# A change to a kernel

A Trainium2 kernel in Tile. Each change is traced through the code before it is run; then its result is given, and at the end why.

## The inputs

From the reference program:

~~~python
D_MODEL = 2048
BATCH = 1
SEQ = 1024
DEPTH = 1
D_MIX = D_MODEL
CONV_K = 4
S5_WIDTH = D_MIX // 4
S5_GROUP = 16
S5_NGROUPS = S5_WIDTH // S5_GROUP
S5_STATE = 64
S5_DT_MIN = 1e-3
S5_DT_MAX = 1e-1
ML_HEADS = 4
ML_DV = 192
ML_DQK = ML_DV // 2
ML_WIDTH = ML_HEADS * ML_DV
ML_QK_DIM = ML_HEADS * ML_DQK
ML_CHUNK = 64
SSD_WIDTH = D_MIX - S5_WIDTH - ML_WIDTH
SSD_HEADDIM = 64
SSD_HEADS = SSD_WIDTH // SSD_HEADDIM
SSD_GROUPS = 4
SSD_RATIO = SSD_HEADS // SSD_GROUPS
SSD_STATE = 128
SSD_CHUNK = 128
SSD_CONV_DIM = SSD_WIDTH + 2 * SSD_GROUPS * SSD_STATE
SSD_DT_MIN = 1e-3
SSD_DT_MAX = 1e-1
IN_SIZES = (S5_WIDTH, S5_WIDTH,
            2 * ML_QK_DIM, ML_WIDTH,
            ML_HEADS, ML_HEADS, ML_WIDTH,
            ML_WIDTH,
            SSD_CONV_DIM, SSD_HEADS, SSD_WIDTH)
N_IN = sum(IN_SIZES)
DEEPNORM_ALPHA = (2.0 * DEPTH) ** 0.25
DEEPNORM_BETA = (8.0 * DEPTH) ** -0.25
EPS = 1e-5
kernel_name = 'hybrid_s5_mlstm_ssd_parallel_heads'
~~~

The reference program's inputs, by name, type and shape:

~~~text
x: float32 [1, 1024, 2048]
w_in: float32 [1, 2048, 6676]
w_out: float32 [1, 2048, 2048]
ln_g: float32 [1, 2048]
ln_b: float32 [1, 2048]
s5_lambda_re: float32 [1, 32, 64]
s5_lambda_im: float32 [1, 32, 64]
s5_log_step: float32 [1, 32]
s5_b_re: float32 [1, 32, 64, 16]
s5_b_im: float32 [1, 32, 64, 16]
s5_c_re: float32 [1, 32, 16, 64]
s5_c_im: float32 [1, 32, 16, 64]
s5_d: float32 [1, 512]
s5_w_glu: float32 [1, 512, 512]
s5_b_glu: float32 [1, 512]
ml_conv_w: float32 [1, 4, 768]
ml_conv_b: float32 [1, 768]
ml_i_bias: float32 [1, 4]
ml_f_bias: float32 [1, 4]
ml_norm_g: float32 [1, 768]
ssd_conv_w: float32 [1, 4, 1792]
ssd_conv_b: float32 [1, 1792]
ssd_dt_bias: float32 [1, 12]
ssd_a_log: float32 [1, 12]
ssd_d: float32 [1, 12]
ssd_norm_g: float32 [1, 768]
~~~

## The kernel

This version passes the check below. Parts that the changes do not touch are left out, as marked.

~~~python
from contextlib import ExitStack, nullcontext
import concourse.bass as bass
import concourse.tile as tile
from concourse import mybir
from concourse.masks import make_identity
from concourse._compat import with_exitstack
F32 = mybir.dt.float32
F32R = mybir.dt.float32r
BF16 = mybir.dt.bfloat16
I32 = mybir.dt.int32
AF = mybir.ActivationFunctionType
ALU = mybir.AluOpType
PSUM = bass.MemoryType.PSUM
DRAM = bass.MemoryType.DRAM
P = 128
L = 1024
D = 2048
HT = 512
NK = 16
EPS = 1e-5
ALPHA = 2.0 ** 0.25
QSC = 96.0 ** -0.5
NEG = -1.0e30
NWARM = 8
NGB, NRB, NZ = 22, 7, 21
NGH, NRH = 27, 3
_W = dict(ssd_conv_w=56, ssd_conv_b=14, ml_conv_w=24, ml_conv_b=6, ssd_d=6, ssd_norm_g=6, ml_norm_g=6, s5_b_glu=4, s5_lre=32, s5_lim=32, s5_lst=32)
_COLS, NCOL = {}, 0
# ... lines 29 to 32 left out
def hybrid_trunk(ctx: ExitStack, tc: tile.TileContext, a: dict, out: bass.AP, dbg=None):
    nc = tc.nc
    pe, act, dve, pool, sync = nc.tensor, nc.scalar, nc.vector, nc.gpsimd, nc.sync
    cp = ctx.enter_context(tc.tile_pool(name="cp", bufs=1))
    xp = ctx.enter_context(tc.tile_pool(name="xp", bufs=8))
    wp = ctx.enter_context(tc.tile_pool(name="wp", bufs=3))
    pj = ctx.enter_context(tc.tile_pool(name="pj", bufs=4, space=PSUM))
    mx = ctx.enter_context(tc.tile_pool(name="mx", bufs=4, space=PSUM))
    dr = ctx.enter_context(tc.tile_pool(name="dr", bufs=1, space=DRAM))
    if dbg is not None:
        mixT = dbg
    else:
        mixT = dr.tile([D, L], F32, name="mixT", tag="mixT")
    def gt(name, shape=(P, HT), dtype=F32):
        return gp.tile(list(shape), dtype, name=name, tag="g")
    def pm(name):
        return mx.tile([P, HT], F32, name=name, tag="mx")
    ident = cp.tile([P, P], F32, name="ident")
    make_identity(nc, ident)
    tri = cp.tile([P, P], F32, name="tri")
    pool.memset(tri, 1.0)
    pool.affine_select(out=tri, in_=tri, pattern=[[1, P]], compare_op=ALU.is_ge, fill=0.0, base=0, channel_multiplier=-1)
    low = cp.tile([P, P], F32, name="low")
    pool.memset(low, 0.0)
    pool.affine_select(out=low, in_=low, pattern=[[1, P]], compare_op=ALU.is_ge, fill=NEG, base=0, channel_multiplier=-1)
    def causal(t):
        pool.affine_select(out=t, in_=t, pattern=[[0, 4], [1, P]], compare_op=ALU.is_ge, fill=0.0, base=0, channel_multiplier=-1)
    ones = cp.tile([P, P], F32, name="ones")
    pool.memset(ones, 1.0 / 768.0)
    sgn = cp.tile([P, 1], F32, name="sgn")
    pool.memset(sgn[0:64], 1.0)
    pool.memset(sgn[64:128], -1.0)
    cols = cp.tile([P, NCOL], F32, name="cols")
    def col(nm, shape=None):
        o, w = _COLS[nm]
        v = cols[:, o:o + w]
        return v if shape is None else v.rearrange("p (x y) -> p x y", x=shape)
    gbias = cp.tile([P, 20], F32, name="gbias")
    Gs = cp.tile([P, 2, 4, 20], F32, name="Gs")
    nega = cp.tile([P, 12], F32, name="nega")
# ... lines 73 to 76 left out
    def late_constants():
        sync.dma_start(out=cols, in_=a["cols"])
        sync.dma_start(out=gbias, in_=a["gate_bias"].partition_broadcast(P))
        sync.dma_start(out=nega, in_=a["ssd_a_log"].partition_broadcast(P))
        yield
        act.activation(out=nega, in_=nega, func=AF.Exp)
        dve.tensor_scalar_mul(nega, nega, -1.0)
        yield
    halo_s = cp.tile([P, 14, 3], F32, name="halo_s")
    halo_q = cp.tile([P, 6, 3], F32, name="halo_q")
    pool.memset(halo_s, 0.0)
    pool.memset(halo_q, 0.0)
    mcar = cp.tile([4, 1], F32, name="mcar")
    pool.memset(mcar, 0.0)
    rho = cp.tile([P, 32], F32, name="rho")
    rowd = [dr.tile([20, HT], F32, name=f"rowd{h}", tag=f"rowd{h}") for h in range(2)]
    def spread(h, row, nm, np_=P):
        t = gt(nm, (np_, HT))
        sync.dma_start(out=t, in_=rowd[h][row].partition_broadcast(np_))
        return t
    s5d = {}
    for nm in ("R", "O", "T"):
        s5d[nm] = dr.tile([8, P, HT], F32, name="s5" + nm, tag="s5" + nm)
    s5d["K"] = dr.tile([240, HT], F32, name="s5K", tag="s5K")
    og = dr.tile([L, 768], F32, name="og", tag="og")
    zg = dr.tile([L, 768], F32, name="zg", tag="zg")
    szd = dr.tile([768, L], F32, name="szd", tag="szd")
    vd = dr.tile([L, 768], F32, name="vd", tag="vd")
    s5d["u"] = dr.tile([L, HT], F32, name="s5u", tag="s5u")
    s5d["z"] = dr.tile([HT, L], F32, name="s5z", tag="s5z")
    class Background:
        def __init__(self):
            self.q, self.acc = [], 0.0
        def add(self, gen, rate=1.0):
            self.q.append((gen, rate))
        def tick(self):
            if not self.q:
                return
            self.acc += self.q[0][1]
            while self.acc >= 1.0 and self.q:
                self.acc -= 1.0
                if next(self.q[0][0], self) is self:
                    self.q.pop(0)
        def finish(self, gen):
            while any(g is gen for g, _ in self.q):
                for _ in self.q[0][0]:
                    pass
                self.q.pop(0)
        def drain(self):
            for g, _ in self.q:
                for _ in g:
                    pass
            self.q, self.acc = [], 0.0
    bg = Background()
    def split(raw, th, tl):
        act.copy(out=th, in_=raw)
        dve.tensor_sub(out=tl, in0=raw, in1=th.bitcast(F32))
    class Tokens:
        def __init__(self, src, nm, early=False):
            self.src, self.nm, self.h, self.l, self.early = src, nm, [], [], early
        def load(self, kk):
            assert kk == len(self.h)
            if self.early:
                self.load_early(kk)
                return
            r = rw.tile([P, 2, HT], F32, name=f"{self.nm}r{kk}", tag="wr")
            sync.dma_start(out=r, in_=self.src(kk))
            th = xp.tile([P, 2, HT], F32R, name=f"{self.nm}h{kk}", tag="xh")
            tl = xp.tile([P, 2, HT], F32R, name=f"{self.nm}l{kk}", tag="xl")
            split(r, th, tl)
            self.h.append(th)
            self.l.append(tl)
        def load_early(self, kk):
            th = xp.tile([P, 2, HT], F32R, name=f"{self.nm}h{kk}", tag="xh")
            tl = xp.tile([P, 2, HT], F32R, name=f"{self.nm}l{kk}", tag="xl")
            if kk == 0:
                W.begin()
            for i in range(2):
                r = gt(f"{self.nm}r{kk}{i}")
                sync.dma_start(out=r, in_=self.src(kk)[:, i])
                split(r, th[:, i], tl[:, i])
                if kk == 0:
                    W.piece(i)
            self.h.append(th)
            self.l.append(tl)
    def raw(src, shape, n):
        r = rw.tile(list(shape), F32, name=n, tag="wr")
        sync.dma_start(out=r, in_=src)
        return r
    class Chain:
        def __init__(self, src, shape, n):
            self.shape, self.n, self.c = shape, n, 0
            self.r = raw(src, shape, n + "r")
        def mix(self, src, op, rev=False, keep=None):
            q = raw(src, self.shape, f"{self.n}q{self.c}")
            self.c += 1
            i0, i1 = (q, self.r) if rev else (self.r, q)
            dve.tensor_tensor(out=self.r, in0=i0, in1=i1, op=op)
            if keep is not None:
                sync.dma_start(out=keep, in_=self.r)
    class Weights:
        def __init__(self):
            self.plan, self.ready, self.at, self.spare, self.chains = [], [], 0, set(), {}
        def emit(self):
            if self.at in self.spare:
                (src, shape), n = self.plan[self.at], f"w{self.at}"
                self.at += 1
                r = raw(src, shape, n + "r")
                th, tl = ([gt(f"{n}{x}{i}", dtype=F32R) for i in range(2)] for x in "hl")
                for i in range(2):
                    split(r[:, i], th[i], tl[i])
                self.ready.append((th, tl))
                return
            (src, shape, *more), n = self.plan[self.at], f"w{self.at}"
            before, after, key = more or ((), (), 0)
            if src is not None:
                self.chains[key] = Chain(src, shape, n)
            chain = self.chains[key]
            for m in before:
                chain.mix(*m)
            th, tl = self.parts()
            split(chain.r, th, tl)
            for m in after:
                chain.mix(*m)
            self.ready.append((th, tl))
        def parts(self):
            shape, n = list(self.plan[self.at][1]), f"w{self.at}"
            self.at += 1
            return wp.tile(shape, F32R, name=n + "h", tag="wh"), wp.tile(shape, F32R, name=n + "l", tag="wl")
        def begin(self):
            src, shape = self.plan[self.at]
            r = rw.tile(list(shape), F32, name=f"w{self.at}r", tag="wr")
            self.first = src, (r, *self.parts())
            self.ready.append(self.first[1][1:])
        def piece(self, i):
            src, (r, th, tl) = self.first
            sync.dma_start(out=r[:, i], in_=src[:, i])
            split(r[:, i], th[:, i], tl[:, i])
        def next(self, ahead=True):
            if not self.ready:
                self.emit()
            t = self.ready.pop(0)
            if ahead and not self.ready and self.at < len(self.plan):
                self.emit()
            return t
    W = Weights()
    def plan_c(t):
        W.plan += [(a["w_c"][t, u], (P, 8, P)) for u in range(2)]
    def plan_t(src, N):
        W.plan += [(src[u], (P, 2, N)) for u in range(8)]
    def proj_c(X, nm):
        ps = pj.tile([P, HT], F32, name=nm + "p", tag="pj")
        for u in range(2):
            wh, wl = W.next()
            for k in range(8):
                K = u * 8 + k
                x_h, x_l = X.h[K // 2][:, K % 2, :], X.l[K // 2][:, K % 2, :]
                pe.matmul(ps, lhsT=wh[:, k, :], rhs=x_h, start=(K == 0), stop=False)
                pe.matmul(ps, lhsT=wh[:, k, :], rhs=x_l, start=False, stop=False)
                pe.matmul(ps, lhsT=wl[:, k, :], rhs=x_h, start=False, stop=(K == 15))
            if u == 0:
                bg.tick()
        return ps
    def proj_pair(X, N, nm, evac, toks, lead):
        ps = {t: pj.tile([P, HT], F32, name=f"{nm}p{t}", tag="pj") for t in toks}
        units = []
        for i in range(8 + lead):
            if i < 8:
                units.append(W.next())
            for t, u in ((toks[0], i), (toks[1], i - lead)):
                if not 0 <= u < 8:
                    continue
                wh, wl = units[u]
                for k in range(2):
                    s_h, s_l = X.h[u][:, k, t * P:(t + 1) * P], X.l[u][:, k, t * P:(t + 1) * P]
                    o = ps[t][:, :N]
                    K = 2 * u + k
                    w_h, w_l = (wh[k], wl[k]) if isinstance(wh, list) else (wh[:, k, :], wl[:, k, :])
                    pe.matmul(o, lhsT=s_h, rhs=w_h, start=(K == 0), stop=False)
                    pe.matmul(o, lhsT=s_h, rhs=w_l, start=False, stop=False)
# ... lines 257 to 260 left out
    def proj_t(X, N, nm, evac, toks=(0, 1, 2, 3), before=None, after=None):
        ps = {t: pj.tile([P, HT], F32, name=f"{nm}p{t}", tag="pj") for t in toks}
        for u in range(8):
# ... lines 264 to 266 left out
            if u in (0, 7):
                order = [(t, k) for t in toks for k in range(2)]
            else:
                order = [(t, k) for k in range(2) for t in toks]
            for t, k in order:
                K = 2 * u + k
# ... lines 273 to 282 left out
    def conv(ps, halo, cw, cb, t, dest, nm):
        stg = sp.tile([P, 3 + HT], F32, name=nm + "st", tag="cst")
        act.copy(out=stg[:, 3:], in_=ps)
        pool.tensor_copy(out=stg[:, 0:3], in_=halo[:, t, :])
        pool.tensor_copy(out=halo[:, t, :], in_=stg[:, HT:HT + 3])
        c = gt(nm + "cv")
        dve.tensor_scalar(out=c, in0=stg[:, 0:HT], scalar1=cw[:, t, 0:1], scalar2=cb[:, t:t + 1], op0=ALU.mult, op1=ALU.add)
        for j in range(1, 4):
            dve.scalar_tensor_tensor(out=c, in0=stg[:, j:j + HT], scalar=cw[:, t, j:j + 1], in1=c, op0=ALU.mult, op1=ALU.add)
        act.activation(out=dest, in_=c, func=AF.Silu)
    def gates(h, G):
        n = f"gt{h}"
        V = G[:, :, 0:16]
        def s16(k):
            return sp.tile([P, 4, 16], F32, name=f"{n}{k}", tag=f"gs{k}", bufs=1)
        t, e, r, s, w, q = (s16(k) for k in "abcdef")
        dve.scalar_tensor_tensor(out=t, in0=V, scalar=-1.0, in1=V, op0=ALU.mult, op1=ALU.min)
        act.activation(out=e, in_=t, func=AF.Exp)
        dve.tensor_scalar_add(r, e, 2.0)
        dve.reciprocal(r, r)
        dve.tensor_mul(out=s, in0=e, in1=r)
        dve.tensor_mul(out=w, in0=s, in1=s)
        dve.tensor_scalar_mul(q, w, 1.0 / 15.0)
        for c in (13.0, 11.0, 9.0, 7.0, 5.0, 3.0):
            dve.scalar_tensor_tensor(out=q, in0=q, scalar=1.0 / c, in1=w, op0=ALU.add, op1=ALU.mult)
        dve.scalar_tensor_tensor(out=q, in0=q, scalar=1.0, in1=s, op0=ALU.add, op1=ALU.mult)
        dve.tensor_scalar_mul(q, q, 2.0)
        DT = sp.tile([P, 4, 12], F32, name=n + "DT", tag="DT")
        LC = gt(n + "LC", (P, 4, 68))
        pool.memset(LC, 0.0)
        dve.scalar_tensor_tensor(out=DT, in0=G[:, :, 0:12], scalar=0.0, in1=q[:, :, 0:12], op0=ALU.max, op1=ALU.add)
        dve.scalar_tensor_tensor(out=LC[:, :, 32:36], in0=G[:, :, 12:16], scalar=0.0, in1=q[:, :, 12:16], op0=ALU.min, op1=ALU.subtract)
        dve.tensor_tensor(out=LC[:, :, 0:12], in0=DT, in1=nega.unsqueeze(1).to_broadcast([P, 4, 12]), op=ALU.mult)
        dve.tensor_copy(out=LC[:, :, 64:68], in_=G[:, :, 16:20])
        return DT, LC
    def cumulate(h, LC):
        n = f"cu{h}"
        ps = pm(n + "cs")
        pe.matmul(ps[:, :144], lhsT=tri, rhs=LC[:, :, 0:36], start=True, stop=True)
        NC = sp.tile([P, 4, 36], F32, name=n + "NC", tag="NC")
        dve.tensor_scalar_mul(NC.rearrange("p c k -> p (c k)"), ps[:, :144], -1.0)
        pr = pm(n + "r")
        for c in range(4):
            pe.matmul(pr[0:36, c * P:(c + 1) * P], lhsT=LC[:, c, 0:36], rhs=tri, start=True, stop=True)
        ac = gt(n + "ac", (12, HT))
        act.copy(out=ac, in_=pr[0:12, :])
        sync.dma_start(out=rowd[h][0:12], in_=ac)
        b = gt(n + "b", (4, HT))
        act.copy(out=b, in_=pr[32:36, :])
        pt = pm(n + "t")
        for c in range(4):
            pe.transpose(pt[0:68, c * P:(c + 1) * P], LC[:, c, :], ident)
        lf = gt(n + "lf", (4, HT))
        act.copy(out=lf, in_=pt[32:36, :])
        ir = gt(n + "ir", (4, HT))
        act.copy(out=ir, in_=pt[64:68, :])
        return NC, b, lf, ir
    def ssd_super(h, sgp, tiles, gx, ys):
        n = f"s{h}{sgp}"
        DT, NC = gx
        xs, BT, CT = tiles[0:3], tiles[3:5], tiles[5:7]
        dtx = hp.tile([P, 4, 6, 64], F32, name=n + "dx", tag="dx")
        Bt, cbs = [None] * 2, [None] * 2
        pbs, Es, Ms, Cs = {}, {}, {}, {}
        wdx, Ss = {}, {}
        El = hp.tile([P, 6, 4], F32, name=n + "El", tag="El", bufs=2)
        def xt(cs):
            for c in cs:
                pt = pm(n + f"xt{c}")
                for t in range(3):
                    pe.transpose(pt[:, t * P:(t + 1) * P], xs[t][:, c * P:(c + 1) * P], ident)
                dve.tensor_tensor(out=dtx[:, c], in0=pt[:, :384].rearrange("p (a b) -> p a b", b=64),
                                  in1=DT[:, c, 6 * sgp:6 * sgp + 6].unsqueeze(2).to_broadcast([P, 6, 64]), op=ALU.mult)
        def cbt(gg):
            cb = pm(n + f"cb{gg}")
            for c in range(4):
                sl = slice(c * P, (c + 1) * P)
                pe.matmul(cb[:, sl], lhsT=BT[gg][:, sl], rhs=CT[gg][:, sl], start=True, stop=True)
            cbs[gg] = gt(n + f"cbs{gg}")
            act.copy(out=cbs[gg], in_=cb)
            causal(cbs[gg])
            bt = pm(n + f"bt{gg}")
            for c in range(4):
                sl = slice(c * P, (c + 1) * P)
                pe.transpose(bt[:, sl], BT[gg][:, sl], ident)
            Bt[gg] = gt(n + f"Bt{gg}")
            act.copy(out=Bt[gg], in_=bt)
        def fetch(k):
            pbs[k] = spread(h, 6 * sgp + k, n + f"A{k}")
        def sel(k):
            Es[k] = gt(n + f"E{k}")
            act.activation(out=Es[k], in_=pbs[k], func=AF.Exp)
            act.copy(out=El[:, k, :], in_=Es[k][:, 127::P])
            if k < 5:
                fetch(k + 1)
        def mask(k):
            hd, gg = 6 * sgp + k, k // 3
            Lm = pbs.pop(k)
            for c in range(4):
                sl = slice(c * P, (c + 1) * P)
                dve.tensor_scalar(out=Lm[:, sl], in0=Lm[:, sl], scalar1=NC[:, c, hd:hd + 1], scalar2=0.0, op0=ALU.add, op1=ALU.min)
            act.activation(out=Lm, in_=Lm, func=AF.Exp)
            if k % 3 == 0:
                wdx[gg] = hp.tile([P, 4, 3, 64], F32, name=n + f"wd{gg}", tag="wd", bufs=2)
            nw = 3 if h == 1 else 4
            dve.tensor_tensor(out=wdx[gg][:, 0:nw, k % 3, :], in0=dtx[:, 0:nw, k, :],
                              in1=Lm[:, 127:(nw - 1) * P + 128:P].unsqueeze(2).to_broadcast([P, nw, 64]), op=ALU.mult)
            dve.tensor_tensor(out=Lm, in0=Lm, in1=cbs[gg], op=ALU.mult)
            Ms[k] = Lm
            dve.tensor_tensor(out=Es[k], in0=Es[k], in1=CT[gg], op=ALU.mult)
            Cs[k] = Es[k]
        def states(gg):
            g = 2 * sgp + gg
            car = st_s[:, g * 192:(g + 1) * 192]
            S = [None if h == 0 else car]
            St = hp.tile([P, 3, 192], F32, name=n + f"S{gg}", tag="S", bufs=2)
            for c in range(4):
                if h == 1 and c == 3:
                    break
                stp = pm(n + f"sp{gg}{c}")
                pe.matmul(stp[:, :192], lhsT=Bt[gg][:, c * P:(c + 1) * P], rhs=wdx[gg][:, c].rearrange("p r d -> p (r d)"), start=True, stop=True)
                o = St[:, c, :] if c < 3 else car
                if S[c] is None:
                    dve.tensor_copy(out=o, in_=stp[:, :192])
                else:
                    for r in range(3):
                        sl = slice(64 * r, 64 * r + 64)
                        dve.scalar_tensor_tensor(out=o[:, sl], in0=S[c][:, sl], scalar=El[:, 3 * gg + r, c:c + 1], in1=stp[:, sl], op0=ALU.mult, op1=ALU.add)
                S.append(o)
            Ss[gg] = S
        def ypair(t):
            y = pm(n + f"y{t}")
            ks = (2 * t, 2 * t + 1)
            for c in range(4):
                sl = slice(c * P, (c + 1) * P)
                for q, k in enumerate(ks):
                    pe.matmul(y[64 * q:64 * q + 64, sl], lhsT=dtx[:, c, k, :], rhs=Ms[k][:, sl], start=(c == 0), stop=False, skip_group_check=True)
            for c in range(4):
                sl = slice(c * P, (c + 1) * P)
                for q, k in enumerate(ks):
                    S = Ss[k // 3][c]
                    if S is not None:
                        pe.matmul(y[64 * q:64 * q + 64, sl], lhsT=S[:, 64 * (k % 3):64 * (k % 3) + 64], rhs=Cs[k][:, sl], start=False, stop=True, skip_group_check=True)
            yt = gt(n + f"yt{t}")
            dve.scalar_tensor_tensor(out=yt, in0=xs[t], scalar=d_col[:, 3 * sgp + t:3 * sgp + t + 1], in1=y, op0=ALU.mult, op1=ALU.add)
            ys.append(yt)
        xt((0, 1))
        fetch(0)
# ... lines 431 to 478 left out
        ps = pm(f"ms{h}")
        pe.matmul(ps, lhsT=ones, rhs=sm, start=True, stop=True)
# ... lines 481 to 490 left out
    def ml_gates(h, G, NC, b, lf, ir, res):
        n = f"mg{h}"
        m = gt(n + "m", (4, HT))
        dve.tensor_tensor_scan(out=m, data0=lf, data1=ir, initial=mcar, op0=ALU.add, op1=ALU.max)
        mst = sp.tile([4, 4], F32, name=n + "mst", tag="mst")
        pool.tensor_copy(out=mst[:, 0:1], in_=mcar)
        pool.tensor_copy(out=mst[:, 1:4], in_=m[:, P - 1:3 * P:P])
        pool.tensor_copy(out=mcar, in_=m[:, HT - 1:HT])
        A = gt(n + "A", (4, HT))
        dve.tensor_tensor(out=A, in0=b, in1=m, op=ALU.subtract)
        sync.dma_start(out=rowd[h][12:16], in_=A)
        A2 = gt(n + "A2", (4, HT))
        ms = mst.unsqueeze(2).to_broadcast([4, 4, P])
        dve.tensor_tensor(out=A2.rearrange("p (c k) -> p c k", k=P), in0=A.rearrange("p (c k) -> p c k", k=P), in1=ms, op=ALU.add)
        sync.dma_start(out=rowd[h][16:20], in_=A2)
        Bj = sp.tile([P, 4, 4], F32, name=n + "Bj", tag="mBj")
        dve.tensor_tensor(out=Bj, in0=G[:, :, 16:20], in1=NC[:, :, 32:36], op=ALU.add)
        yield
        yield
        mt = pm(n + "mt")
        for c in range(4):
            pe.transpose(mt[:, 4 * c:4 * c + 4], m[:, c * P:(c + 1) * P], ident[0:4, 0:4])
        em = sp.tile([P, 16], F32, name=n + "em", tag="mem")
        act.activation(out=em, in_=mt[:, 0:16], func=AF.Exp, scale=-1.0)
        res += [Bj, em]
    def relay(dst, src, t):
        r = t * P
        while r < (t + 1) * P:
            hd = r // 96
            e = min((hd + 1) * 96, (t + 1) * P)
            act.dma_start(out=dst[hd][r - hd * 96:e - hd * 96, :], in_=src[r - t * P:e - t * P, :])
            r = e
    def ml_mix(h, qT, kT, mlg, res):
# ... lines 524 to 526 left out
        msq = sp.tile([P, 16], F32, name=n + "msq", tag="msq")
        dec = sp.tile([96, 4, 4], F32, name=n + "dec", tag="mdec")
        Dm, qs, Pm, wk = [None] * 4, [None] * 4, [None] * 4, [None] * 4
        sprd = {}
        def fetch(hd):
            sprd[hd] = spread(h, 16 + hd, n + f"A2{hd}", 96), spread(h, 12 + hd, n + f"A{hd}")
        def scores(hd):
            E, Dm[hd] = sprd.pop(hd)
            act.activation(out=E, in_=E, func=AF.Exp)
            for c in range(4):
                sl = slice(c * P, (c + 1) * P)
                dve.scalar_tensor_tensor(out=Dm[hd][:, sl], in0=Dm[hd][:, sl], scalar=Bj[:, c, hd:hd + 1], in1=low, op0=ALU.add, op1=ALU.min)
            act.activation(out=Dm[hd], in_=Dm[hd], func=AF.Exp)
            pool.tensor_copy(out=dec[:, hd, :], in_=E[:, P - 1:HT:P])
            dve.scalar_tensor_tensor(out=E, in0=qT[hd], scalar=QSC, in1=E, op0=ALU.mult, op1=ALU.mult)
            qs[hd] = E
# ... lines 543 to 581 left out
        for hd in range(1, 4):
# ... lines 583 to 594 left out
        den = sp.tile([P, 16], F32, name=n + "den", tag="mden")
# ... lines 596 to 598 left out
        nd = sp.tile([P, 16], F32, name=n + "nd", tag="mnd")
# ... lines 600 to 602 left out
        t1 = sp.tile([P, 16], F32, name=n + "t1", tag="mt1")
# ... lines 604 to 628 left out
    def mf_tile(h, hg, t):
        pt = pm(f"mf{h}{t}")
        for c in range(4):
            pe.transpose(pt[:, c * P:(c + 1) * P], hg[c][t // 3][:, (t % 3) * P:(t % 3 + 1) * P], ident)
        o = gt(f"mo{h}{t}")
        dve.tensor_scalar_mul(o, pt, mg_col[:, t:t + 1])
        sync.dma_start(out=mixT[HT + t * P:HT + (t + 1) * P, h * HT:(h + 1) * HT], in_=o)
        yield
    def s5_setup():
        cur = [None, HT, 0]
        def st(shape=(P, 32), dtype=F32):
# ... lines 640 to 651 left out
        mul, add, sub = ALU.mult, ALU.add, ALU.subtract
        MAGIC = 12582912.0
        def ts(o, i, s1, o1, s2=None, o2=None):
            if s2 is None:
                dve.tensor_scalar(out=o, in0=i, scalar1=s1, scalar2=None, op0=o1)
            else:
                dve.tensor_scalar(out=o, in0=i, scalar1=s1, scalar2=s2, op0=o1, op1=o2)
        def stt(o, i, s1, o1, j, o2):
            dve.scalar_tensor_tensor(out=o, in0=i, scalar=s1, in1=j, op0=o1, op1=o2)
        def tt(o, i, j, op, eng=dve):
            eng.tensor_tensor(out=o, in0=i, in1=j, op=op)
        def rnd(o, i, scale=1.0):
            ts(o, i, scale, mul, MAGIC, add)
            ts(o, o, MAGIC, sub)
# ... lines 666 to 681 left out
        def cmul(ore, oim, are, aim, bre, bim, t):
            tt(t[0], are, bre, mul)
            tt(t[1], aim, bim, mul)
            tt(t[2], are, bim, mul)
            tt(t[3], aim, bre, mul)
            tt(ore, t[0], t[1], sub)
            tt(oim, t[2], t[3], add)
        lre, lim, lst = col("s5_lre"), col("s5_lim"), col("s5_lst")
        b1, b2, c1, c2 = (gt("s5" + nm, (P, 32, 16)) for nm in ("b1", "b2", "c1", "c2"))
        for t_, nm in ((b1, "s5_b1"), (b2, "s5_b2"), (c1, "s5_c1"), (c2, "s5_c2")):
# ... lines 692 to 708 left out
        th = st()
# ... lines 710 to 751 left out
        def pw(o0, o1, a0, a1, b):
            w = o1 - o0
            bb = lambda t_: t_[:, b:b + 1, :].to_broadcast([P, w, 32])
            cmul(pdr[:, o0:o1, :], pdi[:, o0:o1, :], pdr[:, a0:a1, :], pdi[:, a0:a1, :], bb(pdr), bb(pdi), [t_[:, 0:w, :] for t_ in tmp])
# ... lines 756 to 788 left out
        def norm(cr, ci, t):
            tt(t[0], cr, cr, mul)
            tt(t[1], ci, ci, mul)
            tt(t[0], t[0], t[1], add)
            ts(t[0], t[0], -0.5, mul, 1.5, add)
            tt(cr, cr, t[0], mul)
            tt(ci, ci, t[0], mul)
# ... lines 796 to 798 left out
        for _ in range(3):
# ... lines 800 to 812 left out
        def grow(cr, ci, k, w, by_r, by_i):
            dve.tensor_copy(out=mr, in_=by_r)
            dve.tensor_copy(out=mi, in_=by_i)
            norm(mr, mi, (q1, q2))
            m3 = lambda t_: t_.unsqueeze(1).to_broadcast([P, w, 32])
            cmul(cr[:, k:k + w, :], ci[:, k:k + w, :], cr[:, k - w:k, :], ci[:, k - w:k, :], m3(mr), m3(mi), [t_[:, 0:w, :] for t_ in tw])
# ... lines 819 to 832 left out
        act.copy(out=f1[0:64], in_=bfr[0:64])
        act.copy(out=f1[64:128], in_=bfi[64:128])
        act.copy(out=f2_[0:64], in_=bfi[0:64])
        act.copy(out=f2_[64:128], in_=bfr[64:128])
        act.mul(a2[0:64], afi[0:64], -1.0)
        act.copy(out=a2[64:128], in_=afi[64:128])
# ... lines 839 to 886 left out
    def s5_batch(sb, gT, ctx_):
        n = f"s5m{sb}"
        bt, hf = sb // 2, sb % 2
        def ld(nm):
            t_ = gt(n + nm)
            sync.dma_start(out=t_, in_=s5d[nm][sb])
            return t_
        def ld_half(nm, r0):
            t_ = gt(n + nm)
            for q in (0, 64):
                sync.dma_start(out=t_[q:q + 64], in_=s5d["T"][sb, r0:r0 + 64])
            return t_
# ... lines 899 to 906 left out
        R = ld("R")
        yield
        ps = pm(n + "U")
        for g in range(4):
            pe.transpose(ps[:, g * P:(g + 1) * P], up[:, g * P:(g + 1) * P], ident)
        U = gt(n + "U")
        act.copy(out=U, in_=ps)
# ... lines 914 to 918 left out
        A = pm(n + "b")
# ... lines 920 to 923 left out
        act.copy(out=As[64:128], in_=A[0:64])
# ... lines 925 to 933 left out
        act.copy(out=ws[64:128], in_=w[0:64])
# ... lines 935 to 940 left out
        O = ld("O")
        M = gt(n + "M", (P, 8, 64))
        K = s5d["K"]
# ... lines 944 to 947 left out
        ps = pm(n + "y")
# ... lines 949 to 954 left out
        Y = ctx_["Y"]
# ... lines 956 to 969 left out
    def s5_mix(gT):
        for b in range(4):
            gT.append([gt(f"gT{b}{h}") for h in range(2)])
        ctxs = [{} for _ in range(4)]
        gens = [s5_batch(sb, gT, ctxs[sb // 2]) for sb in range(8)]
        live, t = [], 0
        while gens or live:
            if gens and t % 2 == 0:
                live.append(gens.pop(0))
            live = [g for g in live if next(g, live) is not live]
            t += 1
            yield
    def glu_split(h, gT, gs):
        gs += [[], []]
        for k in range(4):
            th, tl = (zp.tile([P, HT], F32R, name=f"gg{x}{h}{k}", tag="state") for x in "hl")
            split(gT[k][h], th, tl)
            gs[0].append(th)
            gs[1].append(tl)
            if k % 2:
                yield
    def glu(h, gT, gs):
        gh, gl = gs
        for u in range(2):
            wh, wl = W.next()
            for nn in range(2):
                nb = 2 * u + nn
                ps = pj.tile([P, HT], F32, name=f"glu{h}{nb}", tag="pj")
# ... lines 998 to 1010 left out
    GN, GC = [HT, 404, HT], [(26, 27), (28, 29), (20, 21), (22, 23), (24, 25)]
    sub, add = ALU.subtract, ALU.add
    def right(src, shape, n, early):
        k = dr.tile(list(shape), F32, name=n, tag=n)
        r = {1: (src(0, 0), shape), 2: (src(1, 0), shape), 5: (src(0, 1), shape, ((src(0, 0), sub),), (), n),
             3: (src(1, 1), shape, (), (), n), 7: (src(1, 1), shape, ((src(0, 1), sub),), (), n), 37: (None, shape, ((src(0, 1), sub),), (), n)}
        if early:
            r[6] = None, shape, ((src(1, 1), sub, True),), ((src(1, 0), sub, False, k),), n
            r[4] = k, shape
        else:
            r[6] = None, shape, ((src(1, 1), sub, True, k),), (), n
            r[4] = k, shape, ((src(1, 0), sub),), (), n
        return r
# ... lines 1024 to 1027 left out
    STAGES = ((1,), (2,), (5, 6), (3, 7), (4,))
    both = lambda i, j, jj: [(i, 0), (i, 1), (j, 0), (j, 1), (i, 2), (jj, 2), (i, 3), (i, 4), (jj, 3), (jj, 4)]
    CSEQ = both(5, 6, 6) + both(3, 37, 37) + [(i, g) for i in (4, 1, 2) for g in range(5)]
# ... lines 1031 to 1034 left out
    xs = [{i: dr.tile([P, 2, HT], F32, name=f"xs{i}{u}", tag=f"xs{i}{u}") for i in (5, 6, 3, 7)} for u in range(4)]
    xq = lambda h, k, u: a["xT"][h, 4 * k + u]
    class Operand:
        def __init__(self, i):
            self.i, self.h, self.l = i, [], []
        def put(self, r):
            n = f"p{self.i}{len(self.h)}"
            th = xp.tile([P, 2, HT], F32R, name=n + "h", tag="xh")
            tl = xp.tile([P, 2, HT], F32R, name=n + "l", tag="xl")
            split(r, th, tl)
            self.h.append(th)
            self.l.append(tl)
        def load(self, u):
            assert u == len(self.h)
            src = xs[u][self.i] if self.i in (3, 5, 6, 7) else xq(*{1: (0, 0), 2: (0, 1), 4: (1, 1)}[self.i], u)
            self.put(raw(src, (P, 2, HT), f"p{self.i}{u}r"))
    def aside_1():
        for u in range(4):
            c = Chain(xq(0, 0, u), (P, 2, HT), f"xc{u}")
            c.mix(xq(1, 0, u), sub, False, xs[u][7])
            yield
    def aside_2(X5):
        for u in range(4):
            c = Chain(xq(1, 0, u), (P, 2, HT), f"xd{u}")
            c.mix(xq(1, 1, u), add)
            X5.put(c.r)
            yield
            c.mix(xq(0, 0, u), sub, False, xs[u][6])
            yield
    def aside_3():
        for u in range(4):
            yield
            c = Chain(xs[u][6], (P, 2, HT), f"xe{u}")
            c.mix(xq(0, 1, u), sub, True, xs[u][3])
            yield
            yield
    def aside_4():
        for u in range(4):
            yield
            yield
            c = Chain(xq(1, 0, u), (P, 2, HT), f"xf{u}")
            c.mix(xq(1, 1, u), add, False, xs[u][5])
            yield
# ... lines 1078 to 1097 left out
    def put_c(g, half, blk, c):
        t = GC[g][blk]
        act.activation(out=c, in_=c, func=AF.Silu)
        cols_ = slice(half * HT, (half + 1) * HT)
        if t >= 26:
            act.dma_start(out=s5d["z"][(t - 26) * P:(t - 25) * P, cols_], in_=c)
        else:
            act.dma_start(out=szd[(t - 20) * P:(t - 19) * P, cols_], in_=c)
    def block():
# ... lines 1107 to 1111 left out
        def new(n):
            count.append(n)
            return gt(n) if NZ < len(count) <= 24 else zp.tile([P, HT], F32, name=n, tag="state")
        def plus(o, x, y, op=add):
            dve.tensor_tensor(out=o, in0=x, in1=y, op=op)
# ... lines 1117 to 1171 left out
        def tick():
            bg.tick()
            if aside and next(aside[0], aside) is aside:
                aside.pop(0)
        def unit(i, X, g, u, ps, w):
            wh, wl = w
            N = GN[g]
            order = [(t, k) for t in range(4) for k in range(2)] if u == 3 or u == 0 and (i, g) != (1, 0) else [(t, k) for k in range(2) for t in range(4)]
            for t, k in order:
                K = 2 * u + k
# ... lines 1182 to 1188 left out
        def banks(i, g, p):
            return [p.tile([P, HT], F32, name=f"b{i}{g}{t}", tag="pj" if p is pj else "mx") for t in range(4)]
# ... lines 1191 to 1194 left out
        def ahead(sg, g, i, u):
            if sg == (1,) and g == 1:
                ops[2].load(u)
            elif sg == (2,) and g == 2:
                ops[6].load(u)
            elif sg == (5, 6) and (g, i) == (2, 6):
                ops[3].load(u)
                ops[7].load(u)
            elif sg == (3, 7) and (g, i) == (2, 3):
                ops[4].load(u)
            elif sg == (4,) and g == 1:
                cops[5].load(u)
            elif sg == (4,) and g == 2:
                cops[6].load(u)
        for sg in STAGES:
            if sg == (2,):
                aside.append(aside_2(ops[5]))
            if sg == (5, 6):
                aside.append(aside_3())
            if sg == (3, 7):
                aside.append(aside_4())
                bg.q = [(q, 0.46) for q, _ in bg.q]
            for g in range(3):
                if sg == (5, 6):
                    ps = {5: banks(5, g, pj), 6: banks(6, g, mx)}
                    for u in range(4):
# ... lines 1221 to 1223 left out
                        ahead(sg, g, 6, u)
                else:
                    for i in sg:
                        ps = banks(i, g, pj)
                        for u in range(4):
# ... lines 1229 to 1231 left out
                            ahead(sg, g, i, u)
                if sg == (1,) and g == 0:
                    aside.append(aside_1())
        bg.finish(setup)
        gT, gs = [], ([], [])
# ... lines 1237 to 1242 left out
        for i, g in CSEQ:
            X = cops[i]
            ps = pj.tile([P, HT], F32, name=f"b{i}c{g}", tag="pj")
# ... lines 1246 to 1263 left out
    def sg_tiles(sgp):
        return [3 * sgp + i for i in range(3)] + [6 + 2 * sgp, 7 + 2 * sgp] + [10 + 2 * sgp, 11 + 2 * sgp]
    for _ in range(2):
        W.plan += [(a["w_glu"][u], (P, 4, 256)) for u in range(2)]
    for h in range(2):
        for t in range(14, 20):
            plan_c(t)
        for t in sg_tiles(0):
            plan_c(t)
        for t in sg_tiles(1)[:3]:
            plan_c(t)
        plan_t(a["w_x4"], HT)
    for nb in (0, 1, 2, 3, 0, 1, 2, 3, 3):
        plan_t(a["w_out"][nb], HT)
    W.spare = {len(W.plan) - 8 + i for i in (3, 4, 5)}
    def half(h, X, Xn):
        for t in range(4):
            sync.dma_start(out=vx[:, t, :, 0:192], in_=vd[h * HT + t * P:h * HT + (t + 1) * P, :].rearrange("p (a b) -> p a b", b=192))
        yg, mlg, mm, gx = [], [], [], []
        def pre():
            G = Gs[:, h]
            DT, LC = gates(h, G)
            yield
            yield
            NC, b, lf, ir = cumulate(h, LC)
            gx.extend([DT, NC])
            yield
            yield from ml_gates(h, G, NC, b, lf, ir, mlg)
        bg.add(pre(), 1.5)
        qT = [gt(f"qT{h}{i}", (96, HT)) for i in range(4)]
        kT = [gt(f"kT{h}{i}", (96, HT)) for i in range(4)]
        for t in range(6):
            ps = proj_c(X, f"qk{h}_{t}")
            dst = gt(f"qk{h}_{t}")
            conv(ps, halo_q, cw_q, cb_q, t, dst, f"qc{h}{t}")
            relay(qT if t < 3 else kT, dst, t % 3)
            bg.tick()
        def finish_conv(ps, t):
            dst = gt(f"xc{h}_{t}")
            conv(ps, halo_s, cw_s, cb_s, t, dst, f"xb{h}{t}")
            return dst
        def xbc(ts):
            tiles = []
            for t in ts:
                tiles.append(finish_conv(proj_c(X, f"xbc{h}_{t}"), t))
                bg.tick()
            return tiles
        mix = ml_mix(h, qT, kT, mlg, mm)
        bg.add(mix, 1.8)
        tiles = xbc(sg_tiles(0))
        bg.add(ml_finish(h, mm), 2.0)
        bg.add(ssd_super(h, 0, tiles, gx, yg), 2.0)
        tiles = xbc(sg_tiles(1)[:3])
        ts = sg_tiles(1)[3:]
        ps = [pj.tile([P, HT], F32, name=f"xbc{h}_{t}p", tag="pj") for t in ts]
        for u in range(8):
            wh, wl = W.next()
            order = [(q, k) for q in range(4) for k in range(2)] if u in (0, 7) else [(q, k) for k in range(2) for q in range(4)]
            for q, k in order:
                K, sl = 2 * u + k, slice(q * P, (q + 1) * P)
                x_h, x_l = X.h[u][:, k, :], X.l[u][:, k, :]
                pe.matmul(ps[q], lhsT=wh[:, k, sl], rhs=x_h, start=(K == 0), stop=False)
                pe.matmul(ps[q], lhsT=wh[:, k, sl], rhs=x_l, start=False, stop=False)
                pe.matmul(ps[q], lhsT=wl[:, k, sl], rhs=x_h, start=False, stop=(K == 15))
                if K == 15:
                    tiles.append(finish_conv(ps[q], ts[q]))
            Xn.load(u)
            bg.tick()
        bg.finish(mix)
        bg.add(ssd_super(h, 1, tiles, gx, yg), 2.0)
        bg.add(ssd_finish(h, yg), 2.0)
    lng, lnb = [], []
    def ln_stats(h, t, st):
        mv = sp.tile([P, 2], F32, name=f"mv{h}{t}", tag="mv")
        dve.bn_aggr(out=mv, in_=st[t])
        rs = sp.tile([P, 1], F32, name=f"lrs{h}{t}", tag="lrs")
        dve.tensor_scalar_add(rs, mv[:, 1:2], EPS)
        act.activation(out=rs, in_=rs, func=AF.Sqrt)
        dve.reciprocal(rs, rs)
        return mv, rs
    def layer_norm(h, t, r, st, ready=None):
        mv, rs = ready or ln_stats(h, t, st)
        for nb in range(4):
            o = r[t][nb]
            dve.scalar_tensor_tensor(out=o, in0=o, scalar=mv[:, 0:1], in1=lng[nb], op0=ALU.subtract, op1=ALU.mult)
            dve.scalar_tensor_tensor(out=o, in0=o, scalar=rs, in1=lnb[nb], op0=ALU.mult, op1=ALU.add)
            sync.dma_start(out=out[h * HT + t * P:h * HT + (t + 1) * P, nb * HT:(nb + 1) * HT], in_=o)
            yield
    def outproj(h, X, Xn):
        r = [[None] * 4 for t in range(4)]
        st = [sp.tile([P, 4, 6], F32, name=f"bst{h}{t}", tag=f"bst{t}") for t in range(4)]
        for nb in range(4):
            xn = {}
            def residual(ts):
                for t in ts:
                    xn[t] = gt(f"xn{h}{nb}{t}")
                    sync.dma_start(out=xn[t], in_=a["x"][h * HT + t * P:h * HT + (t + 1) * P, nb * HT:(nb + 1) * HT])
            def ev(t, ps):
                r[t][nb] = gt(f"r{h}{t}{nb}")
                with tc.high_priority() if h == 1 and nb == 3 else nullcontext():
                    dve.scalar_tensor_tensor(out=r[t][nb], in0=xn[t], scalar=ALPHA, in1=ps, op0=ALU.mult, op1=ALU.add)
                    dve.bn_stats(out=st[t][:, nb, :], in_=r[t][nb])
            if h == 1 and nb == 3:
                residual((0, 1))
                proj_t(X, HT, f"op{h}{nb}a", ev, toks=(0, 1))
                residual((2, 3))
                bg.add(layer_norm(h, 0, r, st))
# ... lines 1371 to 1379 left out
                def after(u):
                    if u == 2:
                        residual(range(4))
                    if h == 0 and nb == 3:
                        Xn.load(u)
                proj_t(X, HT, f"op{h}{nb}", ev, after=after)
            if h == 0 and nb == 2:
                bg.drain()
                for j in range(4):
                    for lst, nm in ((lng, "ln_g"), (lnb, "ln_b")):
                        t_ = rp.tile([P, HT], F32, name=f"{nm}{j}", tag="ln") if len(lng) + len(lnb) < 7 else gt(f"{nm}{j}")
# ... lines 1391 to 1396 left out
    X = [Tokens(lambda kk, h=h: a["xT"][h, kk], f"x{h}") for h in range(2)] + [Tokens(mixsrc(h), f"y{h}") for h in range(2)]
    with tc.tile_pool(name="gb", bufs=NGB) as gp, tc.tile_pool(name="rb", bufs=NRB) as rw, tc.tile_pool(name="zp", bufs=NZ) as zp:
        warm = gt("warm", dtype=BF16)
        dve.memset(warm, 0.0)
        wps = mx.tile([P, HT], F32, name="warmp", tag="mx")
        for _ in range(NWARM):
            pe.matmul(wps, lhsT=warm[:, 0:P], rhs=warm, start=True, stop=True)
        X[0] = block()
    gp = ctx.enter_context(tc.tile_pool(name="gh", bufs=NGH))
    rw = ctx.enter_context(tc.tile_pool(name="rh", bufs=NRH))
    sp = ctx.enter_context(tc.tile_pool(name="sp", bufs=2))
    hp = ctx.enter_context(tc.tile_pool(name="hp", bufs=1))
    st_s = hp.tile([P, 768], F32, name="st_s")
    with tc.tile_pool(name="vp", bufs=1) as vp:
        st_m = vp.tile([96, 4, 193], F32, name="st_m")
        vx = vp.tile([P, 4, 4, 193], F32, name="vx")
# ... lines 1413 to 1415 left out
    rp = ctx.enter_context(tc.tile_pool(name="rp", bufs=7))
    outproj(0, X[2], X[3])
    outproj(1, X[3], None)
_OFF = dict(s5u=0, s5z=512, qk=1024, v=1792, i=2560, f=2564, o=2568, mz=3336, xbc=4104, dt=5896, sz=5908)
# ... lines 1420 to 1430 left out
    def tm(m):
        return np.ascontiguousarray(m.reshape(8, 2, P, m.shape[1]).transpose(0, 2, 1, 3))
# ... lines 1433 to 1448 left out
    def dup(v):
        return np.concatenate([v.T, v.T], 0)
    def stack(u, v):
        return np.ascontiguousarray(np.concatenate([u, v], 1).transpose(1, 0, 2))
# ... lines 1453 to 1470 left out
_ORDER = ["x", "xT", "w_c", "w_gv", "w_gt", "w_x4", "w_out", "w_glu", "gate_bias", "ssd_a_log", "cols",
          "s5_b1", "s5_b2", "s5_c1", "s5_c2", "s5_d", "ln_g", "ln_b"]
def kernel(**inputs):
# ... lines 1474 to 1481 left out
    for name in _ORDER:
        v = _np.ascontiguousarray(laid[name])
        arrays[f"in_{name}_dram"] = v
        args[name] = nc.dram_tensor(f"in_{name}_dram", v.shape, _mybir.dt.from_np(v.dtype), kind="ExternalInput").ap()
    o = nc.dram_tensor("out_0_dram", (L, D), F32, kind="ExternalOutput").ap()
# ... lines 1487 to 1491 left out
~~~

## The check

Each version is built for the chip and then run in the instruction-level simulator with its race detector on. The run must end, and the outputs must be finite and agree with the reference within bounds. A version can fail by a data race, a semaphore race, a deadlock, NaN or inf, wrong values, a read of memory that it has not written, or a refusal by the build. The simulator fills memory that was never written with NaN and refuses most reads of bytes that still belong to an earlier tile. Tile gives a tile its slot at its first write; tiles of one tag take their slots in the order in which the code first writes them, while other ready work may be reordered; a deadlock over slots is found when the kernel is built. The race detector takes semaphore waits and drains, with what follows from them, as order. Queue order serves between TensorE's matmuls and transposes, except in the row-tile case below; on another engine it does not order a compute instruction's write after an earlier compute instruction's read, whatever the distance. It also counts as data races, when nothing orders them, two engines on one PSUM bank and 32-partition quadrant, reads included; two matmuls from different row tiles of one tiling mode into one bank and quadrant; and two Pool instructions in which different Q7 cores both read or both write the same 16 partitions, the cores being counted from each operand's start partition. A wait on an engine's compute instruction covers its earlier compute instructions. Most reads of SBUF or PSUM bytes last written under another tensor's name are refused, padding included.

## Change 1, to the kernel above

~~~diff
--- before.py
+++ after.py
@@ -179,15 +179,27 @@
             self.plan, self.ready, self.at, self.spare, self.chains = [], [], 0, set(), {}
         def emit(self):
             if self.at in self.spare:
-                (src, shape), n = self.plan[self.at], f"w{self.at}"
+                (src, shape, _, low_), n = self.plan[self.at], f"w{self.at}"
                 self.at += 1
                 r = raw(src, shape, n + "r")
                 th, tl = ([gt(f"{n}{x}{i}", dtype=F32R) for i in range(2)] for x in "hl")
                 for i in range(2):
-                    split(r[:, i], th[i], tl[i])
+                    act.copy(out=th[i], in_=r[:, i])
+                    sync.dma_start(out=tl[i].bitcast(F32), in_=low_[:, i])
                 self.ready.append((th, tl))
                 return
             (src, shape, *more), n = self.plan[self.at], f"w{self.at}"
+            if more and more[0] in ("keep", "kept"):
+                r = raw(src, shape, n + "r")
+                th, tl = self.parts()
+                if more[0] == "keep":
+                    split(r, th, tl)
+                    sync.dma_start(out=more[1], in_=tl.bitcast(F32))
+                else:
+                    act.copy(out=th, in_=r)
+                    sync.dma_start(out=tl.bitcast(F32), in_=more[1])
+                self.ready.append((th, tl))
+                return
             before, after, key = more or ((), (), 0)
             if src is not None:
                 self.chains[key] = Chain(src, shape, n)
@@ -220,10 +232,19 @@
                 self.emit()
             return t
     W = Weights()
+    lows = {}
+    def plan_low(key, src, shape):
+        if key in lows:
+            W.plan.append((src, shape, "kept", lows[key]))
+        else:
+            lows[key] = dr.tile(list(shape), F32, name=f"low{key}", tag=f"low{key}")
+            W.plan.append((src, shape, "keep", lows[key]))
     def plan_c(t):
-        W.plan += [(a["w_c"][t, u], (P, 8, P)) for u in range(2)]
-    def plan_t(src, N):
-        W.plan += [(src[u], (P, 2, N)) for u in range(8)]
+        for u in range(2):
+            plan_low(f"c{t}_{u}", a["w_c"][t, u], (P, 8, P))
+    def plan_t(nm, src, N):
+        for u in range(8):
+            plan_low(f"{nm}{u}", src[u], (P, 2, N))
     def proj_c(X, nm):
         ps = pj.tile([P, HT], F32, name=nm + "p", tag="pj")
         for u in range(2):
@@ -286,7 +307,7 @@
         pool.tensor_copy(out=stg[:, 0:3], in_=halo[:, t, :])
         pool.tensor_copy(out=halo[:, t, :], in_=stg[:, HT:HT + 3])
         c = gt(nm + "cv")
-        dve.tensor_scalar(out=c, in0=stg[:, 0:HT], scalar1=cw[:, t, 0:1], scalar2=cb[:, t:t + 1], op0=ALU.mult, op1=ALU.add)
+        act.activation(out=c, in_=stg[:, 0:HT], func=AF.Identity, scale=cw[:, t, 0:1], bias=cb[:, t:t + 1])
         for j in range(1, 4):
             dve.scalar_tensor_tensor(out=c, in0=stg[:, j:j + HT], scalar=cw[:, t, j:j + 1], in1=c, op0=ALU.mult, op1=ALU.add)
         act.activation(out=dest, in_=c, func=AF.Silu)
@@ -321,6 +342,8 @@
         pe.matmul(ps[:, :144], lhsT=tri, rhs=LC[:, :, 0:36], start=True, stop=True)
         NC = sp.tile([P, 4, 36], F32, name=n + "NC", tag="NC")
         dve.tensor_scalar_mul(NC.rearrange("p c k -> p (c k)"), ps[:, :144], -1.0)
+        PC = sp.tile([P, 4, 36], F32, name=n + "PC", tag="PC")
+        act.copy(out=PC.rearrange("p c k -> p (c k)"), in_=ps[:, :144])
         pr = pm(n + "r")
         for c in range(4):
             pe.matmul(pr[0:36, c * P:(c + 1) * P], lhsT=LC[:, c, 0:36], rhs=tri, start=True, stop=True)
@@ -336,10 +359,10 @@
         act.copy(out=lf, in_=pt[32:36, :])
         ir = gt(n + "ir", (4, HT))
         act.copy(out=ir, in_=pt[64:68, :])
-        return NC, b, lf, ir
+        return NC, PC, b, lf, ir
     def ssd_super(h, sgp, tiles, gx, ys):
         n = f"s{h}{sgp}"
-        DT, NC = gx
+        DT, PC = gx
         xs, BT, CT = tiles[0:3], tiles[3:5], tiles[5:7]
         dtx = hp.tile([P, 4, 6, 64], F32, name=n + "dx", tag="dx")
         Bt, cbs = [None] * 2, [None] * 2
@@ -380,8 +403,8 @@
             Lm = pbs.pop(k)
             for c in range(4):
                 sl = slice(c * P, (c + 1) * P)
-                dve.tensor_scalar(out=Lm[:, sl], in0=Lm[:, sl], scalar1=NC[:, c, hd:hd + 1], scalar2=0.0, op0=ALU.add, op1=ALU.min)
-            act.activation(out=Lm, in_=Lm, func=AF.Exp)
+                act.activation(out=Lm[:, sl], in_=Lm[:, sl], func=AF.Relu, scale=-1.0, bias=PC[:, c, hd:hd + 1])
+            act.activation(out=Lm, in_=Lm, func=AF.Exp, scale=-1.0)
             if k % 3 == 0:
                 wdx[gg] = hp.tile([P, 4, 3, 64], F32, name=n + f"wd{gg}", tag="wd", bufs=2)
             nw = 3 if h == 1 else 4
@@ -1272,9 +1295,9 @@
             plan_c(t)
         for t in sg_tiles(1)[:3]:
             plan_c(t)
-        plan_t(a["w_x4"], HT)
+        plan_t("x", a["w_x4"], HT)
     for nb in (0, 1, 2, 3, 0, 1, 2, 3, 3):
-        plan_t(a["w_out"][nb], HT)
+        plan_t(f"o{nb}_", a["w_out"][nb], HT)
     W.spare = {len(W.plan) - 8 + i for i in (3, 4, 5)}
     def half(h, X, Xn):
         for t in range(4):
@@ -1285,8 +1308,8 @@
             DT, LC = gates(h, G)
             yield
             yield
-            NC, b, lf, ir = cumulate(h, LC)
-            gx.extend([DT, NC])
+            NC, PC, b, lf, ir = cumulate(h, LC)
+            gx.extend([DT, PC])
             yield
             yield from ml_gates(h, G, NC, b, lf, ir, mlg)
         bg.add(pre(), 1.5)
~~~

### Trace

1. Hunks, in order.
- `emit`, spare branch: unpacks four fields; `th[i]` written by `act.copy`, `tl[i].bitcast(F32)` (tag "g", F32R) filled by a sync DMA from DRAM `low_[:, i]`.
- `emit`, keep/kept branch: "keep" splits and stores `tl.bitcast(F32)` to DRAM; "kept" does `act.copy` into "wh" and a DMA into `tl.bitcast(F32)` (tag "wl").
- `plan_low`, `plan_c`, `plan_t`: new DRAM tiles `low{key}` in `dr`, four-field plan entries.
- `conv`: first tap moves from VectorE to ScalarE, `Identity` with pointer scale and bias; tiles `stg`, `c`.
- `cumulate`: new tile `PC` [P,4,36] in `sp`, ScalarE read of PSUM `ps[:, :144]` (tag "mx").
- `cumulate` return, `ssd_super` unpack: `PC` replaces `NC` in `gx`.
- `mask`: add/min on VectorE becomes `Relu` on ScalarE, then `Exp` with scale -1.
- Plan calls get names "x" and "o{nb}_".
- `pre`: new unpack, `gx.extend([DT, PC])`.

2. Plan order and keys. For h=0 each of tiles 14..19, `sg_tiles(0)` = 0,1,2,6,7,10,11 and `sg_tiles(1)[:3]` = 3,4,5 gives two "keep" entries, 32 in all, then x0..x7 "keep". For h=1 the same 40 keys are "kept". The out-projection list gives o0..o3 "keep", o0..o3 "kept", o3 "kept" again. Could a key collide? `c1_0` and `c10_0` differ through the underscore, and "x", "o" and "c" prefixes are distinct. Is a "kept" entry emitted before its "keep"? `emit` walks `self.at` upward, so the store is traced first, under the same tile `lows[key]`, and Tile orders the load after the store. Each store covers the full shape, so every byte read was written.

3. Spare entries. `len(W.plan) - 8 + i` for i = 3, 4, 5 lie in the last o3 block, all "kept", four fields, so `(src, shape, _, low_)` unpacks. `low_[:, i]` is [P,512] float32, matching `gt` shape (P, HT). Its source o3_3..o3_5 was stored in the first out-projection. The shapes agree.

4. Other plan entries. The `w_glu` entries have two fields, `more` is empty, and the old path runs. The `right()` entries with more than two fields have `more[0]` a tuple such as `((src(0, 0), sub),)` or `()`; comparing a tuple with the string "keep" is False, so they fall through unchanged. `W.begin` unpacks two fields, but is reached only by `load_early` with `early=True`; the printed `Tokens(...)` calls leave it False. Any further use of `begin` or `plan_t` would sit in the lines left out.

5. Low part values. In "kept", `th` is `act.copy` of the same source as in "keep", so it has the same bits, and the stored `tl` is the matching remainder. Both DMA ends are float32 views, so no cast is asked of the sync queue. Is a float32r matmul operand written by a DMA through a float32 view accepted by the build? The Trainium skill does not say; this stays open as a possible refusal that no printed line establishes.

6. Slots of "wh" and "wl", 3 each. First writes still follow plan order: `wh` by ScalarE, `wl` by VectorE in "keep" and by the sync queue in "kept". The load into `wl` of entry n waits for the matmuls of entry n-3, which were traced earlier, since `next` emits only one ahead. In `proj_pair` with the spare entries, the "g" tiles number four per entry as before, and their writers wait only on slots freed by earlier work. The "keep" store adds a reader to `tl` that depends only on the split. No cycle appears in the printed lines.

7. `conv`. The activation computes `stg[:, 0:HT] * cw[:, t, 0:1] + cb[:, t:t+1]`, the same as mult then add, with one rounding instead of two. Both pointers are [P,1] float32 in SBUF `cols`. It reads `stg[:, 0:3]` from the Pool copy and `stg[:, 3:]` from ScalarE's own copy; both are read-after-write on a tile and get waits. `c` is fully written before VectorE's j=1 step reads it.

8. `mask` arithmetic. Old: exp(min(Lm + NC, 0)) with NC = -ps. New: exp(-relu(-Lm + PC)) with PC = ps. Since -max(ps - Lm, 0) = min(Lm - ps, 0), the two agree. With Lm = -3, ps = -1: relu(2) = 2, exp(-2), old exp(min(-2, 0)). With Lm = -1, ps = -3: relu(-2) = 0, exp(0) = 1, old exp(min(2, 0)) = 1. `hd` runs 0..11, inside the 36 columns, all written from the 144 matmul columns. `sel(k)` reads `pbs[k]` into `Es[k]` on ScalarE and `mask` overwrites it on ScalarE; the call order of the two is in the lines left out of `ssd_super`, and the tile dependency is tracked either way.

9. `PC` space and slots. 144 × 4 = 576 bytes per partition, two slots, 1152 bytes; h=0 and h=1 take one each, so nothing waits. The SBUF total is not formed here; an overflow is not shown.

10. The new PSUM read. `ps = pm(n + "cs")` is one bank; the matmul writes 128 partitions × 144 columns. Readers:
- `dve.tensor_scalar_mul(NC..., ps[:, :144], -1.0)`
- `act.copy(out=PC..., in_=ps[:, :144])`

Both cover all four quadrants of the bank. There is no data dependency between them: `NC` and `PC` are separate tiles. The Trainium skill, "PSUM — Partial Sum Buffer", states that two engines on one bank and quadrant at once collide, a ScalarE read against a VectorE read included, and the check counts this as a race. Does anything order the pair? The kernel is traced under Tile, outside any `tile_critical`, and both reads name the same tile `ps`. Tile tracks PSUM by bank and serializes any same-bank pair of two engines within one tensor, so the ScalarE copy gets a wait on the VectorE multiply. That wait closes no cycle: the multiply depends only on the matmul and on an `NC` slot. The release of `ps` now also waits for the copy, before the "mx" slot is reused; `pr` and `pt` take other slots of the four.

11. ScalarE neighbours. The copy into `PC` precedes `act.copy(out=ac, in_=pr[0:12, :])`, a different bank. `relay` and `put_c` DMAs on the ScalarE queue depend on earlier work only. `NC` is still produced and passed to `ml_gates`, where `NC[:, :, 32:36]` is read.

12. Weighing. No fault is certain from the printed lines. The riskiest new access is the ScalarE read of `ps[:, :144]` beside VectorE's; it is closed by both reads going through the single tile from `ps = pm(n + "cs")`, which Tile serializes by bank. Open risks, in the order met: a build refusal over the DMA-written float32r operand or over 1152 more bytes of SBUF, then the bank race if that serialization missed read against read. The forecast is a pass.

Verdict before the run: it passes the check (chance of passing: 62 in 100).

### Result

The version passed the check. It also gave the right result on a Trainium2 chip.

## Why change 1 passed

A near version produced NaN or inf:

~~~text
NonfiniteError: dt.float32@s00A0_8040_set:[[512, 128], [1, 128]]_acted has 2472 nonfinite elements, 15.087890625%
~~~

From that version to this one:

~~~diff
--- before.py
+++ after.py
@@ -343,4 +343,6 @@
         NC = sp.tile([P, 4, 36], F32, name=n + "NC", tag="NC")
         dve.tensor_scalar_mul(NC.rearrange("p c k -> p (c k)"), ps[:, :144], -1.0)
+        PC = sp.tile([P, 4, 36], F32, name=n + "PC", tag="PC")
+        act.copy(out=PC.rearrange("p c k -> p (c k)"), in_=ps[:, :144])
         pr = pm(n + "r")
         for c in range(4):
@@ -358,8 +360,8 @@
         ir = gt(n + "ir", (4, HT))
         act.copy(out=ir, in_=pt[64:68, :])
-        return NC, b, lf, ir
+        return NC, PC, b, lf, ir
     def ssd_super(h, sgp, tiles, gx, ys):
         n = f"s{h}{sgp}"
-        DT, NC = gx
+        DT, PC = gx
         xs, BT, CT = tiles[0:3], tiles[3:5], tiles[5:7]
         dtx = hp.tile([P, 4, 6, 64], F32, name=n + "dx", tag="dx")
@@ -402,5 +404,6 @@
             for c in range(4):
                 sl = slice(c * P, (c + 1) * P)
-                act.activation(out=Lm[:, sl], in_=Lm[:, sl], func=AF.Exp, bias=NC[:, c, hd:hd + 1])
+                act.activation(out=Lm[:, sl], in_=Lm[:, sl], func=AF.Relu, scale=-1.0, bias=PC[:, c, hd:hd + 1])
+            act.activation(out=Lm, in_=Lm, func=AF.Exp, scale=-1.0)
             if k % 3 == 0:
                 wdx[gg] = hp.tile([P, 4, 3, 64], F32, name=n + f"wd{gg}", tag="wd", bufs=2)
@@ -408,5 +411,5 @@
             dve.tensor_tensor(out=wdx[gg][:, 0:nw, k % 3, :], in0=dtx[:, 0:nw, k, :],
                               in1=Lm[:, 127:(nw - 1) * P + 128:P].unsqueeze(2).to_broadcast([P, nw, 64]), op=ALU.mult)
-            dve.scalar_tensor_tensor(out=Lm, in0=Lm, scalar=1.0, in1=cbs[gg], op0=ALU.min, op1=ALU.mult)
+            dve.tensor_tensor(out=Lm, in0=Lm, in1=cbs[gg], op=ALU.mult)
             Ms[k] = Lm
             dve.tensor_tensor(out=Es[k], in0=Es[k], in1=CT[gg], op=ALU.mult)
@@ -1306,6 +1309,6 @@
             yield
             yield
-            NC, b, lf, ir = cumulate(h, LC)
-            gx.extend([DT, NC])
+            NC, PC, b, lf, ir = cumulate(h, LC)
+            gx.extend([DT, PC])
             yield
             yield from ml_gates(h, G, NC, b, lf, ir, mlg)
~~~

The weak place is the decay mask in `mask`. `Lm` carries the cumulative log-decay of each column and `PC` that of each partition. `DT` times `nega` is never positive, so the sum falls along a chunk, and for a column before the partition `Lm + NC` is positive and can be large.

The line `func=AF.Relu, scale=-1.0, bias=PC[:, c, hd:hd + 1]`, followed by `Exp` with `scale=-1.0`, gives exp(min(Lm - PC, 0)). The exponent is never positive. The original kernel had the same guard in `scalar2=0.0, op0=ALU.add, op1=ALU.min`.

The near version ran `func=AF.Exp, bias=NC[:, c, hd:hd + 1]` unclamped and applied `op0=ALU.min` with 1.0 only afterwards. The Trainium skill, "ScalarE: Activation LUTs", gives the result as func(scale × in + bias), so the bias form holds no clamp. The message names `s00A0`, the spread tile of h=0, sgp=0, k=0, in one 128 × 128 slice: 2472 of 16384 elements, 15.09%, which fits within the 8128 non-causal positions.

The rule comes from the code and the message: the clamp must precede `Exp`, because a non-finite activation output stops the run. On a chip the later min with 1.0 would likely have removed those infinities, and `wdx` reads only each chunk's last column; that is not run.

The trace in hindsight. One sentence of step 6 is too broad: in the last o3 block entries 3, 4 and 5 are spare and take no `wl` slot, so entries 6 and 7 follow entries 0 and 1 in that tag, not entry n-3. This does not change the outcome. Step 8 decided it: it proved the `Relu` and `Exp` pair equal to the old clamp, and both examples recount. It never named overflow as what the clamp prevents, and step 12 ranked the PSUM read as riskiest instead. The result settles the open doubts: the build accepted the DMA-filled float32r operand (step 5) and the 1152 added bytes (step 9), the race detector raised nothing on `ps[:, :144]` (step 10), and the chip result was right. "`pr` and `pt` take other slots of the four" in step 10 and "a different bank" in step 11 were guesses about slot choice. Steps 4, 6 and 8 leaned partly on left-out lines.

To carry over. When a clamp-then-`Exp` mask is moved from VectorE to ScalarE, work out the sign and size of the exponent at the masked positions and check that the clamp still comes before `Exp`. A min applied after `Exp` leaves infinities in the intermediate tile.
